# A change to a kernel

A Trainium2 kernel in raw Bass. Each change is traced through the code before it is run; then its result is given, and at the end why.

## The inputs

From the reference program:

~~~python
D_MODEL = 1024
BATCH = 1
SEQ = 256
DEPTH = 4
N_MIXERS = 3
N_A = (DEPTH + 2) // 3
N_B = (DEPTH + 1) // 3
N_C = DEPTH // 3
EPS = 1e-6
GM_CHUNK = 128
GM_GROUPS = 8
GM_INNER = 2 * D_MODEL
GM_GROUP_DIM = GM_INNER // GM_GROUPS
MLA_HEADS = 8
MLA_Q_RANK = D_MODEL // 4
MLA_KV_RANK = D_MODEL // 8
MLA_NOPE = 128
MLA_ROPE = 64
MLA_V = 128
ROPE_THETA = 10000.0
ATTN_BLOCK = 128
HG_HEADS = 8
HG_DK = 128
HG_DV = D_MODEL // HG_HEADS
HG_CHUNK = 64
FF_DIM = 2816
CONV_W = 3
DEPTH_2 = 2
D_MIX = D_MODEL
GROUP_DIM = 64
W_A = D_MIX // 4
W_SSD = D_MIX // 2
W_CONF = D_MIX - W_A - W_SSD
A_CONV = 3
SSD_HEAD_DIM = 64
SSD_HEADS = W_SSD // SSD_HEAD_DIM
SSD_GROUPS = 2
SSD_STATE = 128
SSD_CONV = 4
SSD_CHUNK = 128
SSD_XBC = W_SSD + 2 * SSD_GROUPS * SSD_STATE
CONF_KERNEL = 31
IN_COLS = 3 * W_A + W_SSD + SSD_XBC + SSD_HEADS + 2 * W_CONF
D_FF = ((8 * D_MODEL // 3 + 127) // 128) * 128
N_EXPERTS = 8
TOP_K = 2
D_FF_EXPERT = 7 * D_MODEL // 2
MOE_BLOCK = 128
EPS_2 = 1e-5
def setup_inputs(seed=0):
    out = dict(first_inputs(seed))
    for name, value in second_inputs(seed + 1).items():
        if name != "x":
            out[name + "_2"] = value
    return out
def setup_inputs(seed=0):
    import zlib
    import numpy as np
    out = dict(_drawn_inputs(seed))
    spreads = {}
    factors = {'conf_ln_g_2': 3.507,
     'conf_ln_b_2': 4.223,
     'norm_final_2': 8.125,
     'mla_q_norm_g': 3.006,
     'ssd_norm_w_2': 3.172,
     'norm_ffn_2': 2.934}
    for name, (base, spread) in spreads.items():
        noise = np.random.default_rng([zlib.crc32(name.encode()), seed]).standard_normal(out[name].shape)
        drawn = base * np.exp(spread * noise) if base else spread * noise
        out[name] = __import__('jax').numpy.asarray(drawn.astype(out[name].dtype))
    for name, factor in factors.items():
        out[name] = (out[name] * factor).astype(out[name].dtype)
    return out
~~~

## The kernel

This version passes the check below. Parts that the changes do not touch are left out, as marked.

~~~python
from contextlib import ExitStack
import concourse.bass as bass
from concourse import mybir
import numpy as np
F32 = mybir.dt.float32
I32 = mybir.dt.int32
ALU = mybir.AluOpType
ACT = mybir.ActivationFunctionType
AX_X = mybir.AxisListType.X
P = 128
TOK = 256
D = 1024
KD = D // P
# ... lines 14 to 18 left out
KG = GM_INNER // P
# ... lines 20 to 26 left out
EXPERTS, EF = 8, 3584
KE = EF // P
SLOTS = P
PASSES = EXPERTS + (2 * TOK) // (SLOTS + 1)
LEVELS = [128, 64, 32, 16, 8, 4, 2, 1]
NEG = -1e30
RING = 4
SLAB_TILES = 16
ADA_TILES = 6 * D // P
ADA_FIRST = 16
ADA_RING = 3
SLABS = {
# ... lines 39 to 80 left out
COL, NCOL = column_layout()
# ... lines 82 to 89 left out
    def tick(self):
        self.made += 1
        return self.sem
    def own(self, eng):
        eng.wait_ge(self.sem, self.made)
    def wait(self, eng, n=1):
        self.seen[eng] = self.seen.get(eng, 0) + n
        eng.wait_ge(self.sem, self.seen[eng])
# ... lines 98 to 101 left out
def build(nc, ins, out, stages=STAGES):
    order = program_order(stages)
    first_slab, n = {}, 0
    for sec in order:
        first_slab[sec] = n
        n += SLABS[sec[0]][0]
    with ExitStack() as ctx:
# ... lines 109 to 112 left out
        ring = sb("ring", [P, RING, SLAB_TILES * P])
        X = sb("X", [P, KD, TOK])
        H = sb("H", [P, KD, TOK])
# ... lines 116 to 119 left out
        R = sb("R", [P, 2, TOK])
# ... lines 121 to 123 left out
        vec = sb("vec", [P, NCOL])
        con = sb("con", [P, NCONST])
        mod = sb("mod", [P, DEPTH * 48])
        cact = sb("cact", [P, D])
        aw = sb("aw", [P, ADA_RING, D])
        acol = sb("acol", [P, KD])
        gcol = sb("gcol", [P, KD])
        eps = sb("eps", [P, 2])
        wsbs = sb("wsbs", [P, 2 * GM_GROUPS * P])
        small = sb("small", [P, 64])
# ... lines 134 to 137 left out
        ps = [ctx.enter_context(nc.psum_tensor(f"ps{i}", [P, 512], F32)) for i in range(8)]
# ... lines 139 to 143 left out
        def V(name, i=0, n=1):
            return vec[:, COL[name] + i:COL[name] + i + n]
        def sel(h):
            return con[:, CONST["sel"] + h * P:CONST["sel"] + (h + 1) * P]
        w_ready = [sem(f"w_ready{b}") for b in range(RING)]
# ... lines 149 to 158 left out
        slab_done = sem("slab_done")
# ... lines 160 to 163 left out
        dve_step = Count(sem("dve_step"))
        act_done = Count(sem("act_done"))
        act_pe = Count(sem("act_pe"))
        dve_act = Count(sem("dve_act"))
        dve_pe = Count(sem("dve_pe"))
        h_ready = Count(sem("h_ready"))
# ... lines 170 to 181 left out
        def norm_of(kind, i):
            if kind == "final_1":
                return 0, None, X, COL["final_g"], None, None
            if kind == "final_2":
                return 1, None, H, COL["norm_final_2"], None, None
            if kind in ("hybrid", "swiglu", "moe"):
                return 1, None, H, COL["norm_mix_2" if kind == "hybrid" else "norm_ffn_2"] + i * KD, None, None
            m = i * 48 + (24 if kind == "ffn" else 0)
            return 0, m, H, COL["ffn_g" if kind == "ffn" else "mix_g"] + i * KD, m + KD, m + 2 * KD
# ... lines 191 to 203 left out
        h_total = KD * sum(norm_of(kind, i)[2] is H for kind, i in stages if kind != "ada")
# ... lines 205 to 212 left out
        before, total = {}, dict(freed)
        for sec in order:
# ... lines 215 to 220 left out
        def _(sp):
            sp.dma_start(vec[:, :], ins["vectors"]).then_inc(vec_ready, 16)
# ... lines 223 to 228 left out
            for name, use in order:
# ... lines 230 to 232 left out
                g0 = first_slab[(name, use)]
                src = ins["w_" + name]
                if name == "moe_down":
                    continue
                if name == "moe_up":
                    td = SLABS["moe_down"][1]
                    sp.wait_ge(plan_ready, 1)
                    count = sp.value_load(plan_i[0:1, PASSES:PASSES + 1], min_val=EXPERTS, max_val=PASSES)
                    with sp.Fori(0, count) as p:
                        e = sp.value_load(plan_i[0:1, bass.ds(p, 1)], min_val=0, max_val=EXPERTS - 1)
                        with sp.Fori(0, nu // RING) as i:
                            for b in range(RING):
                                sp.wait_ge(slab_done, p * SPP + i * RING + (g0 + b - RING + 1))
                                sp.dma_start(ring[:, (g0 + b) % RING, 0:tiles * P],
                                             src[e * nu + i * RING + b]).then_inc(w_ready[(g0 + b) % RING], 16)
                        with sp.Fori(0, nd // RING) as i:
                            for b in range(RING):
                                sp.wait_ge(slab_done, p * SPP + i * RING + (g0 + nu + b - RING + 1))
                                sp.dma_start(ring[:, (g0 + nu + b) % RING, 0:td * P],
                                             ins["w_moe_down"][e * nd + i * RING + b])\
                                  .then_inc(w_ready[(g0 + nu + b) % RING], 16)
# ... lines 254 to 257 left out
                if g0 == 0:
                    for b in range(RING):
                        sp.dma_start(ring[:, b, 0:tiles * P], src[use * n + b]).then_inc(w_ready[b], 16)
                    sp.dma_start(wsbs[:, :], ins["spatial"][:, 0, :]).then_inc(spatial_ready, 16)
                    sp.dma_start(posi[:, :], ins["positions"]).then_inc(positions_ready, 16)
                    s = RING
                rounds = (n - s) // RING
                if rounds > 1:
                    with sp.Fori(0, rounds) as i:
                        for b in range(RING):
                            g = g0 + s + b
                            sp.wait_ge(slab_done, i * RING + (g - RING + 1))
                            sp.dma_start(ring[:, g % RING, 0:tiles * P],
                                         src[i * RING + (use * n + s + b)]).then_inc(w_ready[g % RING], 16)
                    s += rounds * RING
                for t in range(s, n):
                    g = g0 + t
                    sp.wait_ge(slab_done, g - RING + 1)
                    sp.dma_start(ring[:, g % RING, 0:tiles * P], src[use * n + t])\
                      .then_inc(w_ready[g % RING], 16)
            h_ready.wait(sp, h_total)
            sp.dma_start(out, H[:, :, :]).then_inc(out_done, 16)
# ... lines 280 to 288 left out
        def _(pe):
            mm = nc.tensor.matmul
            def slab_wait(g, r=0):
                pe.wait_ge(w_ready[g % RING], r * 16 + 16 * (g // RING + 1))
            def banks_back(sec):
                pe.wait_ge(free_act, before[sec]["act"])
                pe.wait_ge(free_dve, before[sec]["dve"])
            def bank_wait(sec, m, r=0):
                _, who = bank_uses(sec[0])
                pe.wait_ge({"act": free_act, "dve": free_dve}[who], r + (before[sec][who] + m - 3))
            def pair(bank, slot, src, n=TOK):
                for j in range(2):
                    for k in range(KD):
# ... lines 302 to 320 stand in the diff
                    pair(ps[t % 4], (g0 + t) % RING, src, n).then_inc(slab_done, 1)
            def deep_body(sec, src, i, kt, per_tile, r0):
                g0 = first_slab[sec]
                per_slab = kt // per_tile
                s = 0
                for m in range(2):
                    pe.wait_ge(free_dve, i * 2 + r0[0] + (before[sec]["dve"] + m - 1))
                    for j in range(2):
                        for part in range(per_tile):
                            g = g0 + s
                            pe.wait_ge(w_ready[g % RING], i * (16 * per_tile) + r0[1] + 16 * (g // RING + 1))
                            for k in range(per_slab):
                                kk = part * per_slab + k
                                last = mm(ps[m][:, j * TOK:(j + 1) * TOK],
                                          ring[:, g % RING, k * P:(k + 1) * P], src[:, kk, :],
                                          start=(kk == 0), stop=(kk == kt - 1))
                            last.then_inc(slab_done, 1)
                            s += 1
            def gemm_deep(sec, src, kt, per_tile):
                banks_back(sec)
                with pe.Fori(0, 2) as i:
                    deep_body(sec, src, i, kt, per_tile, (0, 0))
            def stat(dst, tiles):
                for k, t in enumerate(tiles):
                    last = mm(dst, ones, t, start=(k == 0), stop=(k == len(tiles) - 1))
                return last
            def norm(_):
                for k in range(KD):
                    if k % 2 == 0:
                        dve_pe.wait(pe)
                    last = mm(ps[4][:, 0:TOK], ones, T[:, k, :], start=(k == 0), stop=(k == KD - 1))
# ... lines 352 to 358 stand in the diff
                dve_pe.wait(pe)
                stat(ps[4][:, 256:512], [B[:, k, :] for k in range(KG)]).then_inc(pe_done.sem, 1)
                for q in range(KG // 2):
                    act_pe.wait(pe)
                    if q >= 2:
                        act_pe.wait(pe)
                    for k in range(2):
                        for c in range(2):
                            last = nc.tensor.transpose(ps[4 + q % 2][:, (2 * k + c) * P:(2 * k + c + 1) * P],
                                                       A[:, KG + 2 * q + k, c * P:(c + 1) * P], ident)
                    last.then_inc(pe_done.sem, 1)
                act_pe.wait(pe, 2)
                for q in range(KG // 2):
                    if q >= 2:
                        dve_pe.wait(pe)
                    for k in range(2):
                        for c in range(2):
                            last = mm(ps[6 + q % 2][:, (2 * k + c) * P:(2 * k + c + 1) * P],
                                      B[:, 16 + 2 * q + k, c * P:(c + 1) * P],
                                      wsbs[:, q * P:(q + 1) * P], start=True, stop=True)
                    last.then_inc(pe_done.sem, 1)
# ... lines 380 to 396 stand in the diff
                stat(ps[4][:, 256:512], [B[:, 2, :]]).then_inc(pe_done.sem, 1)
                dve_pe.wait(pe)
                sec = ("mla_qb", 0)
                banks_back(sec)
                for s in range(3):
                    g = first_slab[sec] + s
                    slab_wait(g)
                    for b in range(4):
                        bank_wait(sec, 4 * s + b)
                        for j in range(2):
                            for k in range(2):
                                o = (4 * b + 2 * k + j) * P
                                last = mm(ps[b][:, j * TOK:(j + 1) * TOK], ring[:, g % RING, o:o + P],
                                          A[:, k, :], start=(k == 0), stop=(k == 1))
                        last.then_inc(slab_done if b == 3 else pe_done.sem, 1)
                sec = ("mla_kvb", 0)
                g = first_slab[sec]
                slab_wait(g)
                banks_back(sec)
                for b in range(4):
                    bank_wait(sec, b)
                    for j in range(2):
                        o = (2 * b + j) * P
                        last = mm(ps[b][:, j * TOK:(j + 1) * TOK], ring[:, g % RING, o:o + P], A[:, 2, :],
                                  start=True, stop=True)
                    last.then_inc(pe_done.sem, 1)
                for b in range(4):
                    bank_wait(sec, 4 + b)
                    t, half = b // 2, b % 2
                    last = mm(ps[b][:, :], A[:, 2, t * P:(t + 1) * P],
                              ring[:, g % RING, 1024 + half * 512:1024 + half * 512 + 512], start=True, stop=True)
                    last.then_inc(slab_done if b == 3 else pe_done.sem, 1)
                pe.wait_ge(free_act, before[("mla_o", 0)]["act"])
                dve_pe.wait(pe)
                def scores(h):
                    for q, (lo, hi) in enumerate([(0, P), (P, 384)]):
                        n = hi - lo
                        mm(ps[h % 2][:, lo:hi], B[:, 8 + h, q * P:(q + 1) * P], A[:, 8 + h, 0:n],
                           start=True, stop=False)
                        last = mm(ps[h % 2][:, lo:hi], B[:, 16 + h, q * P:(q + 1) * P], A[:, 3, 0:n],
# ... lines 437 to 439 left out
                for h in range(HEADS):
                    if h + 1 < HEADS:
                        scores(h + 1)
                    dve_pe.wait(pe)
                    for n in range(3):
                        last = nc.tensor.transpose(ps[2 + h % 2][:, n * P:(n + 1) * P],
                                                   T[:, 2 * (h % 2):2 * (h % 2) + 2, :]
                                                   .rearrange("p a t -> p (a t)")[:, n * P:(n + 1) * P], ident)
                    last.then_inc(pe_done.sem, 1)
                    act_pe.wait(pe, 2 if h else 1)
                    pt = T[:, 4 + 2 * (h % 2):6 + 2 * (h % 2), :].rearrange("p a t -> p (a t)")
                    v = B[:, 32:40, :].rearrange("p (t a) c -> p t (a c)", t=2)
                    mm(ps[4 + h % 2][:, 0:TOK], v[:, 0, h * P:(h + 1) * P], pt[:, 0:256], start=True, stop=False)
                    mm(ps[4 + h % 2][:, P:TOK], v[:, 1, h * P:(h + 1) * P], pt[:, 256:384], start=False, stop=True)\
                        .then_inc(pe_done.sem, 1)
# ... lines 455 to 461 stand in the diff
                for b in range(4):
                    slab_wait(g0 + b)
                    bank_wait(sec, 12 + b)
                    for t in range(2):
                        for k in range(KD):
                            last = mm(ps[b][:, t * TOK:(t + 1) * TOK], H[:, k, t * P:(t + 1) * P],
                                      ring[:, (g0 + b) % RING, k * 256:(k + 1) * 256],
                                      start=(k == 0), stop=(k == KD - 1))
                    last.then_inc(slab_done, 1)
                for n, L in enumerate(LEVELS + [0]):
                    if L:
                        dve_pe.wait(pe)
                    if n:
                        dve_pe.wait(pe)
                    for h in range(HEADS):
                        q, k = (B[:, 32 + h, :], B[:, 40 + h, :]) if L else (A[:, h, :], B[:, h, :])
                        if L == 128:
                            last = mm(ps[4 + h // 4][:, (h % 4) * P:(h % 4 + 1) * P], k[:, 0:P], q[:, P:TOK],
                                      start=True, stop=True)
                        else:
                            for t in range(2):
                                o = (h % 2) * TOK + t * P
                                last = mm(ps[4 + h // 2][:, o:o + P], k[:, t * P:(t + 1) * P],
# ... lines 485 to 490 left out
                for h in range(HEADS):
                    o = (h % 2) * TOK
                    mm(ps[h // 2][:, o:o + TOK], iv[:, 0, h * P:(h + 1) * P], att[:, h, 0:TOK],
                       start=True, stop=False)
                    last = mm(ps[h // 2][:, o + P:o + TOK], iv[:, 1, h * P:(h + 1) * P], att[:, h, TOK:384],
                              start=False, stop=True)
                    if h % 2:
                        last.then_inc(pe_done.sem, 1)
                dve_pe.wait(pe)
                for b in range(4):
                    last = mm(ps[4 + b][:, :], ones, B[:, 8 + 2 * b:10 + 2 * b, :], start=True, stop=True)
                last.then_inc(pe_done.sem, 1)
# ... lines 503 to 509 stand in the diff
                    last = nc.tensor.transpose(ps[4][:, n * P:(n + 1) * P],
                                               B[:, 20 + n // 2, (n % 2) * P:(n % 2 + 1) * P], ident)
                last.then_inc(pe_done.sem, 1)
                act_pe.wait(pe)
                for t in range(2):
                    for n in range(4):
                        last = nc.tensor.transpose(ps[5 + t][:, n * P:(n + 1) * P],
                                                   B[:, 12 + n, t * P:(t + 1) * P], ident)
                last.then_inc(pe_done.sem, 1)
                pe.wait_ge(free_act, before[("hy_out", i)]["act"])
                for g in range(SSD_GROUPS):
                    dst = ps[2 + g]
                    mm(dst[:, 0:TOK], B[:, 16 + g, 0:P], B[:, 18 + g, 0:TOK], start=True, stop=True)
                    last = mm(dst[:, TOK:384], B[:, 16 + g, P:TOK], B[:, 18 + g, P:TOK], start=True, stop=True)
                last.then_inc(pe_done.sem, 1)
                def spread(h):
                    mm(ps[h % 2][:, 0:TOK], sel(h), B[:, 21, :], start=True, stop=True).then_inc(pe_done.sem, 1)
                spread(0)
                dve_pe.wait(pe)
                for h in range(SSD_HEADS):
# ... lines 530 to 535 left out
                    mm(y[:, 0:TOK], xd[:, 0:P], m[:, 0:TOK], start=(h % 2 == 0), stop=False)
                    last = mm(y[:, P:TOK], xd[:, P:TOK], m[:, TOK:384], start=False, stop=(h % 2 == 1))
# ... lines 538 to 550 left out
            def moe(_):
                h_ready.wait(pe, KD)
                banks_back(("moe_up", 0))
                for t in range(2):
                    for k in range(KD):
                        last = mm(ps[4][:, t * 8:(t + 1) * 8], H[:, k, t * P:(t + 1) * P],
                                  V("router", k * EXPERTS, EXPERTS), start=(k == 0), stop=(k == KD - 1))
                last.then_inc(pe_done.sem, 1)
                for t in range(2):
                    for k in range(KD):
                        last = nc.tensor.transpose(ps[2 * t + k // 4][:, (k % 4) * P:(k % 4 + 1) * P],
                                                   H[:, k, t * P:(t + 1) * P], ident)
# ... lines 563 to 565 left out
                mm(ps[6][:, 0:8], tri, chosen[0], start=True, stop=True)
                mm(ps[6][:, 8:16], ones, chosen[0], start=True, stop=False)
                mm(ps[6][:, 8:16], tri, chosen[1], start=False, stop=True)
                mm(ps[6][:, 16:24], ones, chosen[0], start=True, stop=False)
                mm(ps[6][:, 16:24], ones, chosen[1], start=False, stop=True).then_inc(pe_done.sem, 1)
                act_pe.wait(pe)
                pe.wait_ge(dve_moe, 1)
                def gather():
                    for k in range(KD):
                        for t in range(2):
                            last = mm(ps[6 + k // 4][:, (k % 4) * SLOTS:(k % 4 + 1) * SLOTS],
# ... lines 577 to 583 left out
                count = pe.value_load(plan_i[0:1, PASSES:PASSES + 1], min_val=EXPERTS, max_val=PASSES)
                with pe.Fori(0, count) as p:
                    with pe.Fori(0, nu // 4) as i:
                        pe.wait_ge(act_moe, p * EV_ACT + 1)
                        for b in range(4):
                            pe.wait_ge(w_ready[(gu + b) % RING],
                                       p * (16 * SPP // RING) + i * 16 + 16 * ((gu + b) // RING + 1))
                            pe.wait_ge(free_dve, p * nu + i * 4 + (f0 + b - 3))
                            pair(ps[b], (gu + b) % RING, hg, SLOTS).then_inc(slab_done, 1)
# ... lines 593 to 600 left out
                    for q in range(4):
                        if q == 2:
                            pe.wait_ge(act_moe, p * EV_ACT + 3)
                        for part in range(4):
                            g = gd + 4 * q + part
                            pe.wait_ge(w_ready[g % RING], p * (16 * SPP // RING) + 16 * (g // RING + 1))
                            for k in range(KE // 4):
                                kk = part * (KE // 4) + k
                                last = mm(ps[4 + q // 2][:, (q % 2) * 256:(q % 2 + 1) * 256], A[:, kk, 0:SLOTS],
                                          ring[:, g % RING, k * 256:(k + 1) * 256],
                                          start=(kk == 0), stop=(kk == KE - 1))
                            last.then_inc(slab_done, 1)
                    pe.wait_ge(act_moe, p * EV_ACT + 5)
                    for m in range(4):
                        if m >= 2:
                            pe.wait_ge(dve_add, p * EV_ADD + m)
                        for j in range(2):
                            o = (2 * m + j) * P
                            last = mm(ps[6 + m % 2][:, j * TOK:(j + 1) * TOK], y_slot[:, o:o + P], gplace_t,
# ... lines 620 to 625 left out
        def _(act):
            af = nc.scalar.activation
            def step(ins):
                ins.then_inc(act_step.tick(), 1)
                act_step.own(act)
            def evac(sec, func, dst, count=None, m0=0):
                g0 = first_slab[sec] + m0
                count = count or SLABS[sec[0]][0]
                rounds = count // 4
                s = 0
                if rounds > 1:
                    with act.Fori(0, rounds) as i:
                        for b in range(4):
                            act.wait_ge(slab_done, i * 4 + (g0 + b + 1))
                            af(dst(i * 4 + b), ps[b][:, :], func).then_inc(free_act, 1)
                    s = rounds * 4
                for t in range(s, count):
                    act.wait_ge(slab_done, g0 + t + 1)
                    af(dst(t), ps[t % 4][:, :], func).then_inc(free_act, 1)
            def root(dst, src, n, e=0):
                return af(dst, src, ACT.Sqrt, bias=eps[:, e:e + 1], scale=1.0 / n)
            def tiles(buf, m0=0):
# ... lines 648 to 655 stand in the diff
                        af(H[:, k, :], T[:, k, :], ACT.Identity, bias=mod[:, shift + k:shift + k + 1])\
                            .then_inc(h_ready.sem, 1)
            def ada(_):
                act.wait_ge(c_ready, 16)
                af(cact[:, :], cact[:, :], ACT.Silu).then_inc(act_done.tick(), 1)
            def gmlp(i):
                j = i // 3
                evac(("gm_in", j), ACT.Gelu_apprx_tanh, tiles(A))
                pe_done.skip(act, 1)
                pe_done.wait(act)
                root(R[:, 0, :], ps[4][:, 256:512], GM_INNER).then_inc(act_done.tick(), 1)
                dve_act.wait(act)
                for k in range(KG):
                    ins = af(A[:, KG + k, :], A[:, KG + k, :], ACT.Identity,
                             bias=V("gm_ln_b", j * KG + k), scale=V("gm_ln_g", j * KG + k))
# ... lines 671 to 681 left out
            def ffn(i):
                sec = ("ff_up", i)
                g0 = first_slab[sec]
                f0 = before[sec]["dve"]
                def one(m, b, i4):
                    act.wait_ge(slab_done, i4 + (g0 + b + 1))
                    act.wait_ge(free_dve, i4 + (f0 + b))
                    for half in range(2):
                        c = m * 8 + (COL["ff_conv"] + i * KF * 8 + half * 4)
                        ins = af(C[:, b % 4, half, :], ps[b % 4][:, half * TOK:(half + 1) * TOK], ACT.Identity,
                                 bias=vec[:, bass.ds(c + 3, 1)], scale=vec[:, bass.ds(c + 2, 1)])
# ... lines 693 to 700 left out
            def swiglu(_):
                g0 = first_slab[("sw_up", 0)]
                with act.Fori(0, KF // 4) as i:
                    for b in range(4):
                        act.wait_ge(slab_done, i * 4 + (g0 + b + 1))
                        af(C[:, b, 0, :], ps[b][:, 0:TOK], ACT.Silu).then_inc(silu_done.sem, 1)
                for m in range(KF // 4 * 4, KF):
                    act.wait_ge(slab_done, g0 + m + 1)
                    af(C[:, m % 4, 0, :], ps[m % 4][:, 0:TOK], ACT.Silu).then_inc(silu_done.sem, 1)
            def mla(_):
                dve_act.wait(act)
                af(B[:, 60, :], B[:, 60, :], ACT.Sin)
                af(B[:, 61, :], B[:, 61, :], ACT.Sin).then_inc(act_done.tick(), 1)
                evac(("mla_a", 0), ACT.Copy, tiles(A))
                pe_done.wait(act)
                root(R[:, 0, :], ps[4][:, 0:TOK], Q_RANK)
                root(R[:, 1, :], ps[4][:, 256:512], KV_RANK).then_inc(act_done.tick(), 1)
                g = first_slab[("mla_qb", 0)]
                for m in range(12):
                    if m % 4 == 3:
                        act.wait_ge(slab_done, g + m // 4 + 1)
# ... lines 722 to 730 left out
                for b in range(4):
                    if b == 3:
                        act.wait_ge(slab_done, g + 1)
# ... lines 734 to 737 left out
                for h in range(HEADS):
# ... lines 739 to 741 left out
                    af(s[:, 0:P], s[:, 0:P], ACT.Exp, bias=small[:, o + 2:o + 3], accum_out=small[:, o + 4:o + 5])
                    af(s[:, P:384], s[:, P:384], ACT.Exp, bias=small[:, o + 3:o + 4],
                       accum_out=small[:, o + 5:o + 6]).then_inc(act_done.tick(), 1)
# ... lines 745 to 753 left out
            def hgrn(_):
                dve_act.wait(act)
                af(lbs[:, 0:4, :], lbs[:, 0:4, :], ACT.Exp).then_inc(act_done.tick(), 1)
                evac(("hg_in", 0), ACT.Copy, tiles(A), count=12)
                act.wait_ge(free_act, before[("hg_in", 0)]["act"] + 12)
                af(A[:, 8:16, :], A[:, 8:16, :], ACT.Sigmoid).then_inc(act_done.tick(), 1)
                g0 = first_slab[("hg_in", 0)] + 12
                iv = A[:, 24:32, :].rearrange("p (t a) c -> p t (a c)", t=2)
                for b in range(4):
                    act.wait_ge(slab_done, g0 + b + 1)
# ... lines 764 to 766 left out
                af(B[:, 8:16, :], B[:, 8:16, :], ACT.Ln).then_inc(act_done.tick(), 1)
                for _ in LEVELS:
                    dve_act.wait(act)
                    step(af(B[:, 24:32, :], B[:, 24:32, :], ACT.Abs))
                    af(B[:, 24:32, :], B[:, 24:32, :], ACT.Exp, scale=-1.0).then_inc(act_done.tick(), 1)
# ... lines 772 to 778 left out
                for b in range(4):
                    ins = root(B[:, 16 + 2 * b:18 + 2 * b, :].rearrange("p a t -> p (a t)"), ps[4 + b][:, :], P)
                ins.then_inc(act_done.tick(), 1)
            def hybrid(i):
# ... lines 783 to 787 left out
                af(A[:, 20:22, :], A[:, 20:22, :], ACT.Sigmoid).then_inc(act_done.tick(), 1)
                dve_act.wait(act)
                step(af(B[:, 20, :], B[:, 20, :], ACT.Exp))
                af(B[:, 20, :], B[:, 20, :], ACT.Ln, bias=ones[:, 0:1])
                af(small[:, 0:1], V("a_log", i), ACT.Exp).then_inc(act_done.tick(), 1)
                pe_done.wait(act)
                af(B[:, 22:24, :].rearrange("p a t -> p (a t)"), ps[4][:, :], ACT.Copy).then_inc(act_done.tick(), 1)
                pe_done.skip(act, 2)
                for h in range(SSD_HEADS):
                    dve_act.wait(act)
                    m = T[:, 4 + 2 * (h % 2):6 + 2 * (h % 2), :].rearrange("p a t -> p (a t)")[:, 0:384]
                    af(m, m, ACT.Exp).then_inc(act_done.tick(), 1)
                pe_done.skip(act, SSD_HEADS + SSD_HEADS // 2)
                pe_done.wait(act)
                root(B[:, 52:54, :].rearrange("p a t -> p (a t)"), ps[0][:, :], 256, 1).then_inc(act_done.tick(), 1)
                pe_done.skip(act, 1)
                pe_done.wait(act)
                root(R[:, 0, :], ps[1][:, TOK:512], W_CONF, 1).then_inc(act_done.tick(), 1)
                dve_act.wait(act)
                for k in range(2):
                    ins = af(B[:, 62 + k, :], A[:, 2 + k, :], ACT.Silu, bias=V("conf_ln_b", i * 2 + k),
                             scale=V("conf_ln_g", i * 2 + k))
                ins.then_inc(act_pe.tick(), 1)
            def moe(_):
                pe_done.skip(act, 1)
                dve_act.wait(act)
                af(small[:, 40:42], small[:, 38:40], ACT.Exp).then_inc(act_done.tick(), 1)
# ... lines 815 to 826 left out
                g0 = first_slab[("moe_up", 0)]
                act.wait_ge(plan_ready, 1)
                count = act.value_load(plan_i[0:1, PASSES:PASSES + 1], min_val=EXPERTS, max_val=PASSES)
                with act.Fori(0, count) as p:
                    with act.Fori(0, nu // 4) as i:
                        for b in range(4):
                            act.wait_ge(slab_done, p * SPP + i * 4 + (g0 + b + 1))
# ... lines 834 to 838 left out
                    for n in range(2):
                        act.wait_ge(slab_done, p * SPP + (g0 + nu + 8 * (n + 1)))
# ... lines 841 to 846 left out
        def _(dve):
            tt, ts, stt = nc.vector.tensor_tensor, nc.vector.tensor_scalar, nc.vector.scalar_tensor_tensor
            def step(ins):
                ins.then_inc(dve_step.tick(), 1)
                dve_step.own(dve)
            def wide(ap, n):
                return ap.rearrange("p (o t) -> p o t", o=1).to_broadcast([P, n, TOK])
            def residual(sec, per_bank, gated):
                g0 = first_slab[sec]
                for m in range(4):
                    dve.wait_ge(slab_done, g0 + per_bank * (m + 1))
                    b = m % 4 if per_bank == 1 else m % 2
                    if gated:
                        for j in range(2):
                            k = 2 * m + j
                            ins = stt(out=X[:, k, :], in0=ps[b][:, j * TOK:(j + 1) * TOK],
                                      scalar=gcol[:, k:k + 1], in1=X[:, k, :], op0=ALU.mult, op1=ALU.add)
                    else:
                        xs = X[:, 2 * m:2 * m + 2, :].rearrange("p a t -> p (a t)")
                        ins = tt(xs, xs, ps[b][:, :], ALU.add)
# ... lines 867 to 869 left out
                squared[0] = True
            squared = [False]
            def square(m):
                xs = X[:, 2 * m:2 * m + 2, :]
                tt(T[:, 2 * m:2 * m + 2, :], xs, xs, ALU.mult).then_inc(dve_pe.tick(), 1)
            def gate_columns(gate):
                step(ts(gcol[:, :], mod[:, gate:gate + KD], 1.0, None, ALU.add))
            def norm(arg):
                _, shift, dst, gain, scale, gate = arg
                pe_done.skip(dve, 1)
                if not squared[0]:
                    for m in range(KD // 2):
# ... lines 882 to 893 stand in the diff
                    ins = stt(out=to[:, k, :], in0=X[:, k, :], scalar=col, in1=R[:, 0, :],
                              op0=ALU.mult, op1=ALU.mult)
                    if shift is not None:
                        ins.then_inc(dve_act.tick(), 1)
                    elif dst is X:
                        if k == KD - 1:
                            step(ins)
                    else:
                        ins.then_inc(h_ready.sem, 1)
            def ada_tile(w, n):
                return stt(out=w, in0=w, scalar=1.0, in1=cact[:, :], op0=ALU.mult, op1=ALU.mult,
                           accum_out=mod[:, n:n + 1])
# ... lines 906 to 909 left out
            def ada_bias(lo, hi):
                dve.wait_ge(ada_used, hi)
                step(tt(mod[:, lo:hi], mod[:, lo:hi], V("ada_b", lo, hi - lo), ALU.add))
            def ada(_):
# ... lines 914 to 917 left out
                act_done.wait(dve)
# ... lines 919 to 922 left out
            def gmlp(i):
# ... lines 924 to 938 left out
                act_done.wait(dve)
                step(nc.vector.reciprocal(R[:, 0, :], R[:, 0, :]))
                tt(v, v, wide(R[:, 0, :], KG), ALU.mult).then_inc(dve_act.tick(), 1)
                pe_done.skip(dve, KG // 2)
                for q in range(KG // 2):
# ... lines 944 to 946 left out
                    step(tt(t.rearrange("p (r c) -> p r c", c=P), ps[6 + q % 2][:, :].rearrange("p (r c) -> p r c", c=P),
                            bs.rearrange("p (o c) -> p o c", o=1).to_broadcast([P, 4, P]), ALU.add))
# ... lines 949 to 951 left out
            def ffn(i):
                sec = ("ff_up", i)
                def one(m):
                    dve.wait_ge(act_conv, i * KF + m + 1)
                    for d in (1, 2):
                        for half in range(2):
                            c = COL["ff_conv"] + i * KF * 8 + m * 8 + half * 4
                            o = C[:, m % 4, half, d:TOK]
                            ins = stt(out=o, in0=ps[m % 4][:, half * TOK:(half + 1) * TOK - d],
                                      scalar=vec[:, c + 2 - d:c + 3 - d], in1=o, op0=ALU.mult, op1=ALU.add)
# ... lines 962 to 991 left out
            def mla(_):
# ... lines 993 to 996 left out
                step(ts(k, ang, float(1 / (2 * np.pi)), 12582912.0, ALU.mult, ALU.add))
                step(ts(k, k, 12582912.0, None, ALU.subtract))
                for part in (6.28125, float(np.float32(0.0019350051879882812)), float(2 * np.pi - 6.28125 - 0.0019350051879882812)):
                    step(stt(out=ang, in0=k, scalar=-part, in1=ang, op0=ALU.mult, op1=ALU.add))
# ... lines 1001 to 1003 left out
                ts(c, k, float(np.pi / 2), None, ALU.add)
                ts(s, ang, V("rope_sign"), None, ALU.mult).then_inc(dve_act.tick(), 1)
                act_done.wait(dve)
# ... lines 1007 to 1010 left out
                step(tt(A[:, 3, :], B[:, 3, :], B[:, 4, :], ALU.add))
                act_done.wait(dve)
                step(nc.vector.reciprocal(R[:, :, :], R[:, :, :]))
                for t in range(3):
                    g = V("q_norm", t) if t < 2 else V("kv_norm")
                    ins = stt(out=A[:, t, :], in0=A[:, t, :], scalar=g, in1=R[:, t // 2, :],
# ... lines 1017 to 1021 left out
                tt(B[:, 16:24, :], B[:, 16:24, :], B[:, 24:32, :], ALU.add).then_inc(dve_pe.tick(), 1)
                pe_done.skip(dve, 1 + 9 + 7)
                for h in range(HEADS):
# ... lines 1025 to 1029 left out
                    for lo in (0, TOK):
                        stt(out=s_[:, lo:lo + P], in0=b[:, lo:lo + P], scalar=ATT_SCALE, in1=negm,
                            op0=ALU.mult, op1=ALU.add)
                    step(ts(s_[:, P:TOK], b[:, P:TOK], ATT_SCALE, None, ALU.mult))
                    nc.vector.tensor_reduce(small[:, o:o + 1], s_[:, 0:P], AX_X, ALU.max)
                    step(nc.vector.tensor_reduce(small[:, o + 1:o + 2], s_[:, P:384], AX_X, ALU.max))
                    ts(small[:, o + 2:o + 4], small[:, o:o + 2], -1.0, None, ALU.mult).then_inc(dve_act.tick(), 1)
                    act_done.wait(dve)
                    step(nc.vector.reciprocal(small[:, o + 6:o + 8], small[:, o + 4:o + 6]))
                    ts(s_[:, 0:P], s_[:, 0:P], small[:, o + 6:o + 7], None, ALU.mult)
                    ts(s_[:, P:384], s_[:, P:384], small[:, o + 7:o + 8], None, ALU.mult).then_inc(dve_pe.tick(), 1)
# ... lines 1041 to 1044 left out
            def hgrn(_):
                lb = lbs[:, 0:4, :]
                src = vec[:, COL["hg_lb"]:COL["hg_lb"] + DEPTH * KD].rearrange("p (d k) -> p d k", d=DEPTH)
                step(tt(lbs[:, 4:6, :], src[:, 0:2, :], src[:, 2:4, :], ALU.max))
                step(tt(lbs[:, 4, :], lbs[:, 4, :], lbs[:, 5, :], ALU.max))
                tt(lb, src, lbs[:, 4:5, :].to_broadcast([P, 4, KD]), ALU.subtract).then_inc(dve_act.tick(), 1)
                act_done.wait(dve)
                step(tt(lbs[:, 4:6, :], lbs[:, 0:2, :], lbs[:, 2:4, :], ALU.add))
                step(tt(lbs[:, 4, :], lbs[:, 4, :], lbs[:, 5, :], ALU.add))
                step(nc.vector.reciprocal(lbs[:, 4, :], lbs[:, 4, :]))
                step(tt(lbs[:, 5, :], lbs[:, 1, :], lbs[:, 2, :], ALU.add))
                step(tt(lbs[:, 0, :], lbs[:, 5, :], lbs[:, 4, :], ALU.mult))
                step(ts(lbs[:, 1, :], lbs[:, 0, :], -1.0, 1.0, ALU.mult, ALU.add))
                act_done.wait(dve)
                for k in range(KD):
                    ins = ts(B[:, 8 + k, :], A[:, 8 + k, :], lbs[:, 1, k:k + 1], lbs[:, 0, k:k + 1],
                             ALU.mult, ALU.add)
                step(ins)
                ts(B[:, 0:8, :], B[:, 8:16, :], -1.0, 1.0, ALU.mult, ALU.add).then_inc(dve_act.tick(), 1)
                act_done.wait(dve)
                for k in range(KD):
                    ins = nc.vector.tensor_tensor_scan(B[:, 16 + k, :], ones_wide, B[:, 8 + k, :], 0.0,
                                                       ALU.mult, ALU.add)
# ... lines 1068 to 1071 left out
                def gather(n):
# ... lines 1073 to 1089 left out
                    else:
                        ins = tt(att[:, :, 0:3:2, :], att[:, :, 0:3:2, :], t4, ALU.add)
# ... lines 1092 to 1095 left out
                for n, L in enumerate(LEVELS):
# ... lines 1097 to 1104 left out
                    act_done.wait(dve)
# ... lines 1106 to 1112 left out
                act_done.wait(dve)
                step(nc.vector.reciprocal(B[:, 16:24, :], B[:, 16:24, :]))
                step(stt(out=B[:, 0:8, :], in0=B[:, 0:8, :], scalar=V("hg_norm"), in1=B[:, 16:24, :],
# ... lines 1116 to 1118 left out
            def causal_conv(dst, src, n, col, taps, bias):
                for k in range(n):
                    w = col(k)
                    if bias:
                        ins = ts(dst(k), src(k), vec[:, w + taps - 1:w + taps], vec[:, w + taps:w + taps + 1],
                                 ALU.mult, ALU.add)
                    else:
                        ins = ts(dst(k), src(k), vec[:, w + taps - 1:w + taps], None, ALU.mult)
                for d in range(1, taps):
                    step(ins)
                    for k in range(n):
                        c = col(k) + taps - 1 - d
                        ins = stt(out=dst(k)[:, d:TOK], in0=src(k)[:, 0:TOK - d], scalar=vec[:, c:c + 1],
                                  in1=dst(k)[:, d:TOK], op0=ALU.mult, op1=ALU.add)
                return ins
            def hybrid(i):
# ... lines 1135 to 1142 left out
                step(ts(B[:, 22, :], A[:, 22, :], V("dt_bias", i), None, ALU.add))
# ... lines 1144 to 1147 left out
                act_done.wait(dve, 2)
                step(tt(B[:, 20, :], B[:, 20, :], B[:, 22, :], ALU.add))
                step(ts(B[:, 23, :], B[:, 20, :], small[:, 0:1], -1.0, ALU.mult, ALU.mult))
                nc.vector.tensor_tensor_scan(B[:, 21, :], ones_wide, B[:, 23, :], 0.0, ALU.mult, ALU.add)\
                    .then_inc(dve_pe.tick(), 1)
                act_done.wait(dve)
# ... lines 1154 to 1169 left out
                def conf_taps(first, end):
                    for d in range(first, min(end, CONF_KERNEL)):
                        for k in range(2):
                            c = COL["conf_conv"] + (i * 2 + k) * 32 + CONF_KERNEL - 1 - d
                            if d == 0:
                                ins = ts(A[:, 2 + k, :], A[:, 18 + k, :], vec[:, c:c + 1], vec[:, c + 1:c + 2],
                                         ALU.mult, ALU.add)
                            else:
                                ins = stt(out=A[:, 2 + k, d:TOK], in0=A[:, 18 + k, 0:TOK - d],
                                          scalar=vec[:, c:c + 1], in1=A[:, 2 + k, d:TOK],
                                          op0=ALU.mult, op1=ALU.add)
# ... lines 1181 to 1183 left out
                for h in range(SSD_HEADS):
# ... lines 1185 to 1190 left out
                    act_done.wait(dve)
                    tt(m, m, cb[:, h // 4, :], ALU.mult).then_inc(dve_pe.tick(), 1)
                pe_done.wait(dve)
                for p in range(4):
                    ins = stt(out=B[:, 36 + p, :], in0=B[:, 12 + p, :], scalar=V("d_skip", i * 4 + p),
                              in1=ps[4 + p][:, 0:TOK], op0=ALU.mult, op1=ALU.add)
# ... lines 1197 to 1204 left out
                act_done.wait(dve)
                step(nc.vector.reciprocal(B[:, 52:54, :], B[:, 52:54, :]))
                for p in range(4):
                    ins = stt(out=B[:, 58 + p, :], in0=B[:, 44 + p, :], scalar=V("ssd_norm", i * 4 + p),
# ... lines 1209 to 1211 left out
                act_done.wait(dve)
                step(nc.vector.reciprocal(R[:, 0, :], R[:, 0, :]))
                tt(A[:, 2:4, :], A[:, 2:4, :], wide(R[:, 0, :], 2), ALU.mult).then_inc(dve_act.tick(), 1)
                residual(("hy_out", i), 1, False)
            def moe(_):
                lg, eq, one, two, l2, gt = [rt[:, n, :, :] for n in range(6)]
                m1, m2, pick = small[:, 32:34], small[:, 34:36], small[:, 36:38]
# ... lines 1219 to 1232 left out
                step(stt(out=l2, in0=one, scalar=NEG, in1=lg, op0=ALU.mult, op1=ALU.add))
                best(two, l2, m2)
                chosen, place_no, gate = [passes[:, n, :, 0:EXPERTS] for n in range(3)]
                tt(chosen, one, two, ALU.add).then_inc(dve_pe.tick(), 1)
                tt(small[:, 38:40], m2, m1, ALU.subtract).then_inc(dve_act.tick(), 1)
                act_done.wait(dve)
                step(ts(small[:, 42:44], small[:, 40:42], 1.0, None, ALU.add))
                step(nc.vector.reciprocal(small[:, 42:44], small[:, 42:44]))
                step(tt(small[:, 44:46], small[:, 40:42], small[:, 42:44], ALU.mult))
                tt(one, one, each(small[:, 42:44]), ALU.mult)
                step(tt(two, two, each(small[:, 44:46]), ALU.mult))
                step(tt(gate, one, two, ALU.add))
# ... lines 1245 to 1248 left out
                step(nc.vector.tensor_tensor_scan(nth, ones[:, 0:EXPERTS], over, 0.0, ALU.mult, ALU.add))
                experts = con[:, CONST["expert"]:CONST["expert"] + EXPERTS]
                nc.vector.tensor_copy(plan[:, 0:EXPERTS], experts)
                ts(plan[:, PASSES:PASSES + 1], nth[:, EXPERTS - 1:EXPERTS], float(EXPERTS), None, ALU.add)
                for j in range(PASSES - EXPERTS):
                    step(stt(out=hot, in0=nth, scalar=float(j + 1), in1=over, op0=ALU.is_equal, op1=ALU.mult))
                    o = EXPERTS + j
                    for n in range(3):
                        step(tt(lg, passes[:, n, :, 0:EXPERTS],
                                hot.rearrange("p (t e) -> p t e", t=1).to_broadcast([P, 2, EXPERTS]), ALU.mult))
                        step(nc.vector.tensor_reduce(passes[:, n, :, o:o + 1].rearrange("p t o -> p (t o)"), lg,
                                                     AX_X, ALU.add))
                    ts(passes[:, 1, :, o:o + 1], passes[:, 1, :, o:o + 1], float(SLOTS), None, ALU.subtract)
                    step(tt(lg[:, 0, :], experts, hot, ALU.mult))
                    step(nc.vector.tensor_reduce(plan[:, o:o + 1], lg[:, 0, :], AX_X, ALU.add))
# ... lines 1264 to 1273 left out
                count = dve.value_load(plan_i[0:1, PASSES:PASSES + 1], min_val=EXPERTS, max_val=PASSES)
                with dve.Fori(0, count) as p:
# ... lines 1276 to 1284 left out
                    for m in range(4):
                        dve.wait_ge(pe_moe, p * EV_PE + 4 + m)
                        xs = X[:, 2 * m:2 * m + 2, :].rearrange("p a t -> p (a t)")
                        tt(xs, xs, ps[6 + m % 2][:, :], ALU.add).then_inc(dve_add, 1)
                dve.wait_ge(dve_add, count * EV_ADD + 1)
            nc.vector.memset(eps[:, 0:1], EPS).then_inc(eps_ready, 1)
            nc.vector.memset(eps[:, 1:2], EPS_2).then_inc(eps_ready, 1)
            nc.vector.memset(small[:, 47:48], 0.0).then_inc(dve_add, 1)
            for b in range(CREDIT):
                nc.vector.memset(small[:, 48 + b:49 + b], 0.0).then_inc(free_act, 1)
                nc.vector.memset(small[:, 56 + b:57 + b], 0.0).then_inc(free_dve, 1)
# ... lines 1296 to 1310 left out
def lay_out(v):
# ... lines 1312 to 1315 left out
    a["w_ada"] = f["ada_w"].transpose(0, 2, 1).reshape(DEPTH * ADA_TILES, P, D)
    a["c_rows"] = np.broadcast_to(f["c"].reshape(1, D), (P, D))
# ... lines 1318 to 1320 left out
    r1, r2, z = w[:, 384:416], w[:, 416:448], zeros(D, 64)
    a["w_mla_a"] = pairs(np.concatenate([w[:, :384], r1, r2, z, r2, r1, z, zeros(D, P)], 1))
# ... lines 1323 to 1335 left out
    for w in f["w_in_2"]:
        hy.append(pairs(np.concatenate([w[:, :2304], w[:, 2312:], w[:, 2304:2312], zeros(D, 120), zeros(D, P)], 1)))
# ... lines 1338 to 1347 left out
    def taps(w, b, tiles):
        rows = [w] if b is None else [w, b[None]]
# ... lines 1350 to 1392 left out
def kernel(**inputs):
# ... lines 1394 to 1405 left out
    return _np.ascontiguousarray(got.transpose(2, 1, 0)).reshape(1, TOK, D)
~~~

## The check

Each version is built for the chip and then run in the instruction-level simulator with its race detector on. The run must end, and the outputs must be finite and agree with the reference within bounds. A version can fail by a data race, a semaphore race, a deadlock, NaN or inf, wrong values, a read of memory that it has not written, or a refusal by the build. The simulator fills memory that was never written with NaN and refuses most reads of bytes that still belong to an earlier tile.

## Change 1, to the kernel above

~~~diff
--- before.py
+++ after.py
@@ -302,19 +302,36 @@
                         last = mm(bank[:, j * n:(j + 1) * n], ring[:, slot, k * 256 + j * P:k * 256 + j * P + P],
                                   src[:, k, :], start=(k == 0), stop=(k == KD - 1))
                 return last
+            def pair_as_made(bank, slot):
+                for j in range(2):
+                    for k in range(KD):
+                        if j == 0:
+                            h_ready.wait(pe)
+                        last = mm(bank[:, j * TOK:(j + 1) * TOK], ring[:, slot, k * 256 + j * P:k * 256 + j * P + P],
+                                  H[:, k, :], start=(k == 0), stop=(k == KD - 1))
+                return last
             def gemm(sec, src, n=TOK, slabs=None):
                 g0 = first_slab[sec]
                 count = slabs or SLABS[sec[0]][0]
                 banks_back(sec)
-                rounds = count // 4
                 s = 0
+                if src is H:
+                    slab_wait(g0)
+                    bank_wait(sec, 0)
+                    pair_as_made(ps[0], g0 % RING).then_inc(slab_done, 1)
+                    for t in range(1, min(4, count)):
+                        slab_wait(g0 + t)
+                        bank_wait(sec, t)
+                        pair(ps[t], (g0 + t) % RING, src, n).then_inc(slab_done, 1)
+                    s = min(4, count)
+                rounds = (count - s) // 4
                 if rounds > 1:
                     with pe.Fori(0, rounds) as i:
                         for b in range(4):
-                            slab_wait(g0 + b, i)
-                            bank_wait(sec, b, i * 4)
-                            pair(ps[b], (g0 + b) % RING, src, n).then_inc(slab_done, 1)
-                    s = rounds * 4
+                            slab_wait(g0 + s + b, i)
+                            bank_wait(sec, s + b, i * 4)
+                            pair(ps[b], (g0 + s + b) % RING, src, n).then_inc(slab_done, 1)
+                    s += rounds * 4
                 for t in range(s, count):
                     slab_wait(g0 + t)
                     bank_wait(sec, t)
@@ -352,7 +369,6 @@
                 last.then_inc(pe_done.sem, 1)
             def gmlp(i):
                 j = i // 3
-                h_ready.wait(pe, KD)
                 gemm(("gm_in", j), H)
                 pe.wait_ge(free_act, before[("gm_out", j)]["act"])
                 stat(ps[4][:, 0:TOK], [A[:, KG + k, :] for k in range(KG)]).then_inc(pe_done.sem, 1)
@@ -380,17 +396,14 @@
                 dve_pe.wait(pe, 2)
                 gemm_deep(("gm_out", j), A, KG, 1)
             def ffn(i):
-                h_ready.wait(pe, KD)
                 gemm(("ff_up", i), H)
                 g_ready.wait(pe, KF)
                 gemm_deep(("ff_down", i), A, KF, 2)
             def swiglu(_):
-                h_ready.wait(pe, KD)
                 gemm(("sw_up", 0), H)
                 pe.wait_ge(free_dve, before[("sw_down", 0)]["dve"])
                 gemm_deep(("sw_down", 0), A, KF, 2)
             def mla(i):
-                h_ready.wait(pe, KD)
                 gemm(("mla_a", 0), H)
                 dve_pe.wait(pe)
                 stat(ps[4][:, 0:TOK], [B[:, 0, :], B[:, 1, :]])
@@ -455,7 +468,6 @@
                 act_pe.wait(pe)
                 gemm(("mla_o", 0), B[:, 40:48, :])
             def hgrn(i):
-                h_ready.wait(pe, KD)
                 sec = ("hg_in", 0)
                 gemm(sec, H, slabs=12)
                 g0 = first_slab[sec] + 12
@@ -503,7 +515,6 @@
                 dve_pe.wait(pe)
                 gemm(("hg_o", 0), B[:, 32:40, :])
             def hybrid(i):
-                h_ready.wait(pe, KD)
                 gemm(("hy_in", i), H)
                 dve_pe.wait(pe)
                 for n in range(4):
@@ -648,8 +659,10 @@
                 return lambda m: buf[:, bass.ds(m * 2 + m0, 2), :].rearrange("p a t -> p (a t)")
             def norm(arg):
                 e, shift = arg[0], arg[1]
+                af(small[:, 46:47], eps[:, e:e + 1], ACT.Ln)
                 pe_done.wait(act)
-                root(R[:, 0, :], ps[4][:, 0:TOK], D, e).then_inc(act_done.tick(), 1)
+                step(af(R[:, 1, :], ps[4][:, 0:TOK], ACT.Ln, bias=eps[:, e:e + 1], scale=1.0 / D))
+                af(R[:, 0, :], R[:, 1, :], ACT.Exp, scale=-0.5).then_inc(act_done.tick(), 1)
                 if shift is not None:
                     for k in range(KD):
                         dve_act.wait(act)
@@ -882,12 +895,11 @@
                         square(m)
                 squared[0] = False
                 if shift is not None:
-                    stt(out=acol[:, :], in0=mod[:, scale:scale + KD], scalar=1.0, in1=vec[:, gain:gain + KD],
-                        op0=ALU.add, op1=ALU.mult)
+                    step(stt(out=acol[:, :], in0=mod[:, scale:scale + KD], scalar=1.0, in1=vec[:, gain:gain + KD],
+                             op0=ALU.add, op1=ALU.mult))
                     if gate < ADA_FIRST or gate >= ADA_TILES // 2:
                         gate_columns(gate)
                 act_done.wait(dve)
-                step(nc.vector.reciprocal(R[:, 0, :], R[:, 0, :]))
                 for k in range(KD):
                     col = acol[:, k:k + 1] if shift is not None else vec[:, gain + k:gain + k + 1]
                     to = T if shift is not None else dst
~~~

### Trace

1. The hunks in order.
- New `pair_as_made`: PE waits `h_ready` once per k while j == 0. It reads H and the ring and writes one bank.
- `gemm`: for `src is H`, up to four slabs are peeled off (ps[0] to ps[3]). The loop and tail start at s.
- `gmlp`, `ffn`, `swiglu`, `mla`, `hgrn`, `hybrid`: `h_ready.wait(pe, KD)` is removed.
- ACT `norm`: adds a one-column Ln into small[:, 46]. The Sqrt becomes Ln into R[:, 1], a step, then Exp into R[:, 0].
- DVE `norm`: the acol write is wrapped in `step`, and the stepped reciprocal of R[:, 0] is removed.

2. `h_ready` counts. Does each stage still consume KD = 8? `wait(eng, n=1)` raises `seen` by one and waits for it. In `pair_as_made` the j == 0 pass runs k = 0..7, so the first stage waits for 1, 2, ... 8, and the j == 1 pass adds none. The next stage waits for 9..16. `moe` keeps its own wait of KD. The calls are outside any `Fori`, so the Python count is right. Gemms on B (such as "mla_o", "hg_o") take no such wait and had none of their own. All six stages that lost the wait call `gemm(..., H)`, and `src is H` holds for that object.

3. Does count k+1 mean that H[:, k] has landed? With a shift, ACT writes `af(H[:, k, :], T[:, k, :], ...)` with `.then_inc(h_ready.sem, 1)` in k order. The PSUM page of the Trainium skill states that the ScalarE and VectorE queues are strict FIFO and that engine-attached updates fire on completion. Without a shift, DVE increments in k order. The two producers belong to different stages. A later stage's increments follow a residual that needs the whole gemm, and that gemm has consumed all eight counts. No increment of another stage can meet an intermediate wait.

4. Later readers of H. Slabs t = 1..3, the loop and `hgrn`'s extra four slabs are issued by PE after the wait for count 8, so every H tile is covered.

5. Loop arithmetic, with `hgrn` and count = 12. The peel does t = 0..3 in ps[0..3], s = 4, rounds = (12 - 4)//4 = 2. At i = 0, b = 0: `slab_wait(g0 + 4, 0)` requires 16*((g0+4)//4 + 1), and `bank_wait(sec, 4, 0)` requires before + 4 - 3 = before + 1, the release of bank 0's first use. At i = 1, b = 3: `slab_wait(g0+7, 1)` is the count for slab g0+11, and bank_wait is 4 + before + 7 - 3 = before + 8, the release of m = 7, which used bank 3. Afterwards s = 4 + 8 = 12 and the tail is empty. Slot (g0+4+b) % 4 equals (g0+b) % 4, as RING is 4. A count of 3 gives min = 3, rounds = 0 and no tail. A count of 8 gives rounds = 1, not above 1, so the tail does t = 4..7 in ps[t % 4]. For a non-H source s = 0 reproduces the earlier code. One slab_done increment per slab is kept, so the SP, ACT and DVE waits see the same sequence.

6. Early start of ps[0]. Can a reader of banks 0..3 still be active? `banks_back(sec)` waits both free counters for everything before the section, and the first matmul also waits for the first H tile. That tile follows the stage's `act_done`, behind all earlier ACT and DVE instructions. The norm's readers use ps[4] only, so bank 0 is not shared while its group waits half built.

7. Deadlock. While PE stalls at k, the missing H tile needs, with a shift, DVE's T[:, k] write and then ACT's Identity, and without a shift DVE's own write of H[:, k]. All of these depend on `act_done`, which needs only the PE norm matmul already issued. The slab wait depends on earlier slab_done values. No cycle forms.

8. ACT norm, first new instruction. `af(small[:, 46:47], eps[:, e:e + 1], ACT.Ln)` runs before `pe_done.wait`. It gives ln(1e-6) = -13.8 or ln(1e-5) = -11.5, finite. eps is written by DVE memsets with `eps_ready`; ACT's wait on it is in omitted lines. The old norm had no eps wait of its own, so it must stand before the norm, though its exact place is unseen. Column 46 falls between the printed uses 44:46 and 47:48; the base `o` in `mla` is omitted. Even if it reached 46, DVE's writes there follow act_done waits, and ACT's last attention products follow PE and DVE work on those columns. Nobody reads the new value. The next write of column 46 comes after an `act_step.own` wait on a later ACT instruction.

9. R[:, 1]. Who might still read it? The printed reader is `mla`, in `R[:, t // 2, :]` at t = 2. The norm's Ln comes after `pe_done.wait(act)`, whose matmul consumed squares that DVE issued later than that read and signalled on completion. The write is ordered after it. The read-after-write between Ln and Exp is covered by `step`, whose `own` waits on completion. Operands are legal: ScalarE reads PSUM ps[4] and writes SBUF, with a [P,1] bias and an immediate scale.

10. Value. R[:, 1] = ln(sum/D + eps), and exp(-0.5 * that) = 1/sqrt(sum/D + eps), exactly what Sqrt then reciprocal gave. The mean is non-negative and eps positive, so Ln has a positive argument. The ScalarE page of the Trainium skill gives exp a measured error of up to 165 ULP, near 2e-5 relative, small for a normalisation factor.

11. DVE norm. The removed `step(reciprocal)` also covered the acol write before its use as a pointer scalar. Is acol stale now? The added `step(stt(out=acol...))` waits for completion itself, and gate_columns has its own step. R[:, 0] is now produced by ACT, and `act_done.wait(dve)` covers Exp, which carries the tick. Without a shift, col comes from vec and X was already read by the squares; the end of `residual` is omitted, but those squares needed X settled before this point. T overwrites follow PE's reads through act_done.

12. Forecast. The riskiest new access is PE reading H[:, k] as it is made, closed by `h_ready.wait(pe)` per k with in-order producers. Next is acol, closed by the new step. Remaining doubt lies in omitted uses of small column 46, R[:, 1] and the eps wait. A pass is expected.

Verdict before the run: it passes the check (chance of passing: 90 in 100).

### Result

The version passed the check.

## Why change 1 passed

A near version failed with a data race:

~~~text
RaceCondition: Single-core race (core 0)
READ(acol) without proper synchronization with prior op WRITE(acol) which is DVE instruction #33, but this READ is only synchronized with DVE instructions through #32.
Prior Instruction I-7564 : DVE TensorScalarPtr wait:S[dve_step]>=1 out=[dt.float32@acol_set:[[8, 128], [1, 8]]] in=[dt.float32@mod_set+8:[[192, 128], [1, 8]], 1, dt.float32@vec_set+192:[[1422, 128], [1, 8]]] op0=AluOpType.add reverse0=False op1=AluOpType.mult reverse1=False apply_transpose=False is_tensor_scalar_addr=False is_scalar_tensor_tensor=True is_tensor_tensor_scan=False negate_second_output=False 
[cut]
~~~

From that version to this one:

~~~diff
--- before.py
+++ after.py
@@ -896,6 +896,6 @@
                 squared[0] = False
                 if shift is not None:
-                    stt(out=acol[:, :], in0=mod[:, scale:scale + KD], scalar=1.0, in1=vec[:, gain:gain + KD],
-                        op0=ALU.add, op1=ALU.mult)
+                    step(stt(out=acol[:, :], in0=mod[:, scale:scale + KD], scalar=1.0, in1=vec[:, gain:gain + KD],
+                             op0=ALU.add, op1=ALU.mult))
                     if gate < ADA_FIRST or gate >= ADA_TILES // 2:
                         gate_columns(gate)
~~~

The easiest place to break was the DVE norm. The old `step(nc.vector.reciprocal(R[:, 0, :], R[:, 0, :]))` did two jobs. It inverted the root, and its completion wait also covered the earlier write of `acol`, which the k loop reads as the scalar `acol[:, k:k + 1]`. The change moves the inversion to ScalarE and removes that wait.

`act_done.wait(dve)` cannot replace it. Exp follows PE's sum over squares that DVE issued before the `acol` write. For the first mixing norm, `gate` is 16. Since `ADA_FIRST` is 16 and `ADA_TILES // 2` is 24, `gate_columns(gate)` and its step are skipped.

The near version leaves the `stt` bare. Its message names that write of `acol` as DVE instruction #33, with the read synchronized only through #32. The passing version wraps the same `stt` in `step`. The checker's rule, seen in the message for this DVE pair, is that a same-engine read needs a wait or an explicit drain covering the write. The VectorE page agrees that queue order and DRAIN do not make such a read safe.

The early PE reads hold because each k of the j == 0 pass consumes one `h_ready` count. Six stages lose a wait for eight and regain eight single waits.

The trace in hindsight. The forecast was right. Step 11 decided it: it saw that the removed reciprocal step had also covered `acol`, and closed this with the new step. It did not work out that `gate_columns` is skipped at gate 16, which makes the new step indispensable there. No conclusion proves false, but two supporting statements do not hold. Step 8 says that the `eps_ready` wait "must stand before the norm" because the old norm had none. The old read of `eps` came after `pe_done.wait(act)`, which orders it behind the DVE squares, so the old code alone does not prove an earlier wait. Step 9 calls the `stt` in `mla` the printed reader of R[:, 1], but the printed `reciprocal(R[:, :, :], R[:, :, :])` there reads it too; it has its own step before that `stt`, so the ordering argument still holds. Recounted: eight `h_ready` waits per stage, a bank wait of before + 8 at the last loop trip of `hgrn`, and a slab wait equal to that of g0 + 11. Step 8 rested on left-out lines for the `eps_ready` wait and the base `o`. Step 11 leaned on partly unseen `residual` lines. The pass settles these for the simulator; no chip run is shown.

To carry over. When an instruction with a completion wait is removed because its result is now made on another engine, list every earlier read and write that the wait also covered, and check the branch in which no other step runs.
